# A change to a kernel

A Trainium2 kernel in raw Bass. Each change is traced through the code before it is run; then its result is given, and at the end why.

## The inputs

From the reference program:

~~~python
D_MODEL = 1024
BATCH = 1
SEQ = 1024
DEPTH = 1
DEC_BATCH = 8
DEC_SEQ = 4
PAST_LEN = 2048
PAGE_SIZE = 128
NORM_EPS = 1e-6
SSD_D_INNER = D_MODEL
SSD_HEAD_DIM = 64
SSD_N_HEADS = SSD_D_INNER // SSD_HEAD_DIM
SSD_N_GROUPS = 4
SSD_D_STATE = 128
SSD_CONV = 4
SSD_CHUNK = 128
SSD_CONV_DIM = SSD_D_INNER + 2 * SSD_N_GROUPS * SSD_D_STATE
ATT_WINDOWS = (128, 512, 2048)
ATT_DILATIONS = (1, 4, 16)
ATT_N_GROUPS = 3
ATT_HEADS = 8
ATT_HEAD_DIM = 64
ATT_WIDTH = ATT_HEADS * ATT_HEAD_DIM
ROPE_DIM = ATT_HEAD_DIM // 4
ROPE_THETA = 500000.0
MEM_LEN = 256
MEM_HEADS = 4
MEM_HEAD_DIM = 128
MEM_WIDTH = MEM_HEADS * MEM_HEAD_DIM
N_BRANCHES = 3
IN_SIZES = (SSD_D_INNER, SSD_CONV_DIM, SSD_N_HEADS, ATT_N_GROUPS * 3 * ATT_WIDTH, ATT_WIDTH, MEM_WIDTH, MEM_WIDTH, N_BRANCHES * D_MODEL)
D_IN_PROJ = sum(IN_SIZES)
NEG_INF = -1e30
kernel_name = 'hybrid_ssd_dilated_attn_decoder_step'
~~~

The reference program's inputs, by name, type and shape:

~~~text
x_prompt: float32 [1, 1024, 1024]
x_sample: float32 [8, 4, 1024]
mem_prompt: float32 [1, 256, 1024]
cache_win128_kv: float32 [8, 128, 2, 8, 64]
cache_win512_kv: float32 [8, 512, 2, 8, 64]
cache_win2048_kv: float32 [8, 2048, 2, 8, 64]
cache_mem_kv: float32 [8, 256, 2, 4, 128]
state_conv: float32 [8, 3, 2048]
state_ssm: float32 [8, 16, 64, 128]
norm_in_w: float32 [1024]
w_in: float32 [1024, 12304]
conv_w: float32 [4, 2048]
conv_b: float32 [2048]
dt_bias: float32 [16]
a_log: float32 [16]
d_skip: float32 [16]
ssd_norm_w: float32 [1024]
mem_norm_w: float32 [1024]
w_mem_kv: float32 [1024, 1024]
w_br_ssd: float32 [1024, 1024]
w_br_att: float32 [512, 1024]
w_br_mem: float32 [512, 1024]
w_out: float32 [1024, 1024]
norm_f_w: float32 [1024]
~~~

## The kernel

This version passes the check below. Parts that the changes do not touch are left out, as marked.

~~~python
from contextlib import ExitStack
import numpy as np
import concourse.bass as bass
from concourse import mybir
F32 = mybir.dt.float32
F32R = mybir.dt.float32r
ALU = mybir.AluOpType
ACT = mybir.ActivationFunctionType
AX = mybir.AxisListType.X
P = 128
D = 1024
KT8 = D // P
SEQ = 1024
NB = SEQ // P
BS, TS = 8, 4
NS = BS * TS
TOK = SEQ + NS
MEM = 256
HEADS, HD = 8, 64
AW = HEADS * HD
MH, MD = 4, 128
GROUPS = ((128, 1), (512, 4), (2048, 16))
NG = len(GROUPS)
# ... lines 24 to 33 left out
CW = 256
THIRD = TOK // 3
OROW = AW + 2 * HEADS
# ... lines 37 to 40 left out
def constants():
    i = np.arange(P)
    ident = (i[:, None] == i[None, :]).astype(np.float32)
    neg = np.float32(-1e30)
    prev = np.where(i[None, :] >= i[:, None], np.float32(0), neg)
    diag = np.where(i[None, :] <= i[:, None], np.float32(0), neg)
# ... lines 47 to 65 left out
    old = np.where(i[None, :] >= t_of[:, None], np.float32(0), neg)
    new = []
    for half in range(2):
        b_of = 4 * half + i // 32
        kb, kt = np.arange(NS) // TS, np.arange(NS) % TS
        mine = kb[None, :] == b_of[:, None]
# ... lines 72 to 81 stand in the diff
    at, offset = {}, 0
    for name, a in parts.items():
        at[name] = (offset, offset + a.shape[1])
        offset += a.shape[1]
    return np.ascontiguousarray(np.concatenate(list(parts.values()), 1), dtype=np.float32), at
CONST, CONST_AT = constants()
NCONST = CONST.shape[1]
NAMES = ['x_prompt', 'x_sample', 'mem_prompt', 'cache_win128_kv', 'cache_win512_kv', 'cache_win2048_kv',
         'cache_mem_kv', 'state_conv', 'state_ssm', 'norm_in_w', 'w_in', 'conv_w', 'conv_b', 'dt_bias', 'a_log',
         'd_skip', 'ssd_norm_w', 'mem_norm_w', 'w_mem_kv', 'w_br_ssd', 'w_br_att', 'w_br_mem', 'w_out', 'norm_f_w']
# ... lines 92 to 97 stand in the diff
        chunks.append((kind, detail, src, col))
        return len(chunks) - 1
# ... lines 100 to 108 left out
        kind = chunks[n][0]
        if kind in ("mk", "mv"):
# ... lines 111 to 120 left out
    units = []
# ... lines 122 to 129 left out
    def heads_steps(qkv):
        steps, waiting = [], []
        for n in qkv:
            kind = chunks[n][0]
            for t in range(NB + 1):
                now = [waiting.pop(0)] if len(waiting) >= 3 or (kind == "v" and waiting) else []
# ... lines 136 to 140 left out
    def around(todo, steps):
        groups = []
        for i in range(len(todo) + 1):
            cur, old = todo[i:i + 1], todo[i - 1:i] if i else []
# ... lines 145 to 176 left out
    for g in range(NG):
        for h in range(2):
# ... lines 179 to 182 left out
            todo = [unit("att", g, b, h) for b in range(NB)]
    sched += beside(todo, take(N_TAIL_FILL))
    sets = []
    for b in range(BS):
        for t in range(TS):
# ... lines 188 to 193 stand in the diff
            steps += [[s] for s in project(n) + [("split", n)]]
        return steps
    steps = gate_steps(N_SAMPLE_FILL)
    side = [[]] * 7
# ... lines 198 to 203 left out
    for n, x in enumerate(sets):
        group.append(("skey", n))
        weight += 1
        if weight >= 4:
# ... lines 208 to 218 stand in the diff
        core.append([("ssd", c, 0)] + ([("ssd", c - 1, 5)] if c else []))
        core += [[("ssd", c, 1)], [("ssd", c, 2)]]
        core.append(([("ssd", c - 1, 6)] if c else []) + [("ssd", c, 3)])
        core.append([("ssd", c, 4)])
# ... lines 223 to 256 left out
    for s in [s for s in sched if s[0] == "split"]:
# ... lines 258 to 266 stand in the diff
    for s in sched:
# ... lines 268 to 279 left out
        kind, detail = chunks[n][0], chunks[n][1]
# ... lines 281 to 301 left out
    for c, k in enumerate(slot_stores):
        row = list(stored_before[-1])
# ... lines 304 to 334 left out
    with ExitStack() as ctx:
        def sem(name):
            return ctx.enter_context(nc.semaphore(name))
        def sb(stack, name, shape, dt=F32):
            return stack.enter_context(nc.sbuf_tensor(name, shape, dt))
# ... lines 340 to 349 left out
        bank = [ctx.enter_context(nc.psum_tensor(f"bank{i}", [P, 512], F32)) for i in range(8)]
        con = sb(ctx, "con", [P, NCONST])
        def table(name):
            a, b = CONST_AT[name]
            return con[:, a:b]
# ... lines 355 to 360 left out
        stage = ExitStack()
        rows = sb(stage, "rows", [P, 4, CW])
        fraw_a = sb(stage, "fraw_a", [P, 3 + SEQ + BS * (TS + 3)])
        soft = sb(stage, "soft", [P, 2, 4, CW])
        softT = sb(stage, "softT", [P, 2, 4, 2, P])
        obuf = sb(stage, "obuf", [P, 2, OROW])
        nmax = sb(stage, "nmax", [P, 2, 4])
        mstat = sb(stage, "mstat", [P, 2, 12])
        wdt_raw = sb(stage, "wdt_raw", [P, KT8, SH])
        wdt_hi = sb(stage, "wdt_hi", [P, KT8, SH], F32R)
        wdt_lo = sb(stage, "wdt_lo", [P, KT8, SH], F32R)
        convw = sb(stage, "convw", [P, 80])
# ... lines 373 to 378 stand in the diff
        zt = sb(stage, "zt", [P, D])
        btok = sb(stage, "btok", [P, SG * SN])
        CBm = sb(stage, "CBm", [P, SG, P])
        acc0 = sb(stage, "acc0", [P, TOK])
        stage.close()
        stage = ExitStack()
        yBh = sb(stage, "y_s_hi", [P, KT8, TOK], F32R)
        stage.close()
        stage = ExitStack()
        orows = sb(stage, "orows", [P, NB + 1, D])
        stage.close()
        stage = ExitStack()
# ... lines 391 to 396 left out
        area = ExitStack()
# ... lines 398 to 405 left out
        area = ExitStack()
# ... lines 407 to 411 left out
        area = ExitStack()
# ... lines 413 to 416 left out
        area = ExitStack()
# ... lines 418 to 420 left out
        mtmp = sb(area, "mtmp", [P, AW])
        mst = sb(area, "mst", [P, 2, AW])
        mw = sb(area, "mw", [P, 128])
        area.close()
# ... lines 425 to 446 stand in the diff
        xdt = sb(area, "xdt", [P, D])
# ... lines 448 to 458 left out
        area = ExitStack()
# ... lines 460 to 464 left out
        area.close()
        area = ExitStack()
        normf = sb(area, "normf", [P, D])
        osq = sb(area, "osq", [P, D])
# ... lines 469 to 482 stand in the diff
        xres = acc1[:, 0:4 * CW].rearrange("p (s c) -> p s c", s=4)
# ... lines 484 to 543 left out
        def perm_pairs(i, buf, spare):
            at = range(KT8) if i % 2 == 0 else range(KT8 - 1, -1, -1)
# ... lines 546 to 608 left out
        norms_before, turns_before, scored_before, nn, nt, ns = {}, {}, {}, 0, 0, 0
# ... lines 610 to 625 left out
        for o in range(o_count):
            a = max(a for a in o_use if o_use[a] == o)
            row = list(o_stores_before[-1])
# ... lines 629 to 660 left out
        s_kv = [sem(f"s_kv{i}") for i in range(6)]
# ... lines 662 to 676 left out
        s_g2 = sem("s_g2")
# ... lines 678 to 685 stand in the diff
        s_qsh = sem("s_qsh")
# ... lines 687 to 689 left out
        s_kr = sem("s_kr")
        s_od = sem("s_od")
        s_oT = sem("s_oT")
# ... lines 693 to 699 left out
        s_so = sem("s_so")
        s_sost = sem("s_sost")
        s_sp = sem("s_sp")
        s_spz = sem("s_spz")
        s_sqc = sem("s_sqc")
        s_sqt = sem("s_sqt")
        s_sv = sem("s_sv")
        s_sx = sem("s_sx")
        s_szt = sem("s_szt")
# ... lines 709 to 715 stand in the diff
        s_zt = sem("s_zt")
# ... lines 717 to 735 left out
        for n, (kind, b, g, t) in enumerate(sets):
# ... lines 737 to 743 left out
        def keys_evicted(eng, v):
            if on_act[v]:
                eng.wait_ge(s_skA, sum(on_act[:v + 1]))
            else:
                eng.wait_ge(s_skD, v + 1 - sum(on_act[:v + 1]))
        dt_cols = fraw_a[0:SH, 3:3 + TOK]
        def fraw_of(c):
# ... lines 751 to 758 stand in the diff
            return (Lflat if b % 2 == 0 else xflat)[0:NS, 512:1024]
# ... lines 760 to 791 left out
        def wait_row_stores(eng, s):
            for i in range(4):
                eng.wait_ge(s_row[i], 16 * stored_before[slots_before[s]][i])
            for i in range(2):
                eng.wait_ge(s_ost[i], 16 * o_stores_before[-1][i])
# ... lines 797 to 819 left out
        def _(sp):
# ... lines 821 to 825 left out
            for s in sched:
# ... lines 827 to 858 left out
                elif s[0] == "sprep":
                    g = s[1]
                    src = qkv_s[:, :, 3 * AW * g:3 * AW * g + 3 * AW].rearrange("a n (j c) -> a n j c", j=3)
                    if g:
                        sp.wait_ge(s_sqt, g)
                        if g == 2:
# ... lines 865 to 877 stand in the diff
                            sp.dma_start(mq[:, h, :], featT[FT_QMEM + h, :, SEQ:]).then_inc(s_spz, 16)
                            sp.dma_start(mzs[:, h, :], featT[FT_ZMEM + h, :, SEQ:]).then_inc(s_spz, 16)
                        sp.dma_start(zas[0:NS, :], zarow[SEQ:]).then_inc(s_spz, 16)
# ... lines 881 to 887 stand in the diff
                            sp.wait_ge(s_km, key_prod[old][0] + 1)
# ... lines 889 to 895 stand in the diff
                        cache = io[("cache_win128_kv", "cache_win512_kv", "cache_win2048_kv")[g]][b]
                        if g:
                            cache = cache.rearrange("(n r) s h d -> r n s h d", r=GROUPS[g][1])[t]
                        src = cache[:, kv].rearrange("n h d -> n (h d)")
                    sp.dma_start(kvring[:, q % NRING, :], src).then_inc(s_kv[q % NRING], 16)
# ... lines 901 to 981 left out
        def _(pool):
# ... lines 983 to 990 left out
            for s in sched:
                if s[0] == "tok":
# ... lines 993 to 1004 left out
                    else:
# ... lines 1006 to 1021 left out
                        elif t == NB:
                            g, half = detail
                            j = "qkv".index(kind)
                            c0 = (g * 3 + j) * AW + CW * half
# ... lines 1026 to 1048 left out
                elif s[0] == "pv":
# ... lines 1050 to 1056 left out
                    else:
# ... lines 1058 to 1066 left out
                        for p0, np_, dst in dsts:
                            pool.dma_start(dst, obuf[p0:p0 + np_, o % 2, 0:HROW]).then_inc(s_ost[o % 2], 16)
# ... lines 1069 to 1073 left out
                elif s[0] == "sprep":
                    g = s[1]
# ... lines 1076 to 1082 stand in the diff
                    for i in range(2):
                        pool.dma_start(yT[8 + 4 * i:12 + 4 * i, :, SEQ:].rearrange("h p n -> p h n"), ysam[:, i, :, :]).then_inc(s_sost, 16)
# ... lines 1085 to 1143 left out
        def _(act):
            nchain = [0]
            def link(ins):
                nchain[0] += 1
                ins.then_inc(s_act, 1)
                act.wait_ge(s_act, nchain[0])
            def split_hi(n):
                act.wait_ge(s_w, 32 * (n + 1))
# ... lines 1152 to 1157 stand in the diff
                    m = P if i < 10 else NS
# ... lines 1159 to 1300 left out
                elif s[0] == "sprep":
# ... lines 1302 to 1307 left out
                    else:
                        act.activation(qS[0:NS, g - 1, :], qkS[:, 0, :], ACT.Copy).then_inc(s_qsh, 1)
                    act.wait_ge(s_snp, g + 1)
                    act.activation(sTn[:, g, :], bank[7][0:NS, 0:256], ACT.Copy).then_inc(s_snc, 1)
                elif s[0] == "skey" and s[1] in turn_no and on_act[turn_no[s[1]]]:
# ... lines 1313 to 1316 left out
                    act.activation(kset[:, v % 2, :, :], bank[5 + v % 2][:, :].rearrange("p (i n) -> p i n", i=4), ACT.Copy).then_inc(s_skA, 1)
                elif s == ("ssoft", 0):
# ... lines 1319 to 1328 stand in the diff
                    act.activation(mrow, mrow, ACT.Exp, bias=sstat[:, 9:10], scale=MD ** -0.5,
# ... lines 1330 to 1343 stand in the diff
                    act.activation(hrow[:, 1, :], hrow[:, 1, :], ACT.Exp).then_inc(s_s0a, 1)
# ... lines 1345 to 1354 left out
                elif s[0] == "ya":
# ... lines 1356 to 1359 left out
                    act.activation(yAh[:, k, :], ya_slot(k), ACT.Copy).then_inc(s_yah, 1)
                elif s[0] == "yb":
                    k = s[1]
                    at = k % 3
                    act.wait_ge(s_kv[at], kv_loads(at) + 16 * len(range(at, KT8, 3)) + 16 * (k // 3 + 1))
                    if k == 6:
                        act.wait_ge(s_p1st[0], 16 * KT8 // 2)
                    act.activation(yBh[:, k, :], yb_slot(k), ACT.Copy).then_inc(s_yah, 1)
                elif s[0] == "ssd":
                    _, c, q = s
                    m = P if c < NB else NS
# ... lines 1371 to 1377 stand in the diff
                        act.activation(xtok[0:m, 0:512], bank[3][0:m, :], ACT.Copy)
                        act.activation(xtok[0:m, 512:D], bank[4][0:m, :], ACT.Copy).then_inc(s_dxt, 1)
                        act.wait_ge(s_db, c + 1)
                        act.activation(btok[0:m, :], bank[5][0:m, :], ACT.Copy).then_inc(s_dbt, 1)
# ... lines 1382 to 1414 left out
                elif s[0] == "ssd_sb":
# ... lines 1416 to 1420 left out
                    act.activation(sprev(b)[:, 512:D], bank[4][:, :], ACT.Copy).then_inc(s_ec, 1)
                elif s[0] == "ssd_st":
                    act.wait_ge(s_eo, BS)
                    act.activation(yoT[:, :, :], bank[7][:, 0:KT8 * NS].rearrange("p (i n) -> p i n", i=KT8), ACT.Copy).then_inc(s_ec, 1)
                elif s[0] == "p1" and s[4] == 0:
                    ft = chunks[s[1]][1] + s[2]
                    act.wait_ge(s_g1[s[3]], 16 * (ft + 1))
                    if FT_GATE + 8 * (s[3] + 1) + ft in raw_gates:
# ... lines 1429 to 1435 stand in the diff
                    _, n, f, j = s
# ... lines 1437 to 1442 left out
                    act.activation(mTh[:, ft, THIRD * j:THIRD * j + THIRD], yraw2[:, THIRD * j:THIRD * j + THIRD], ACT.Copy).then_inc(s_mh, 1)
# ... lines 1444 to 1453 left out
        def _(dve):
            nchain = [0]
            def link(ins):
                nchain[0] += 1
                ins.then_inc(s_dve, 1)
                dve.wait_ge(s_dve, nchain[0])
            def split_lo(n):
# ... lines 1461 to 1466 stand in the diff
                dve.wait_ge(s_km, x + 1)
                dve.tensor_reduce(sT[:, g, 8 * tok:8 * tok + 8], prod[:, x % 2, :].rearrange("p (h d) -> p h d", h=HEADS),
                                  AX, ALU.add).then_inc(s_kr, 1)
# ... lines 1470 to 1472 left out
            for s in sched:
# ... lines 1474 to 1506 left out
                elif s[0] == "tok" and chunks[s[1]][0] in ("q", "k"):
# ... lines 1508 to 1512 left out
                    at = 3 * NB if t == NB else g * NB + t
# ... lines 1514 to 1673 left out
                elif s[0] == "sprep":
                    g = s[1]
                    if g == 0:
                        dve.wait_ge(s_mgt, NB)
                        for i in range(2):
# ... lines 1679 to 1687 stand in the diff
                        dve.wait_ge(s_qsh, g)
                        dve.tensor_tensor(qS[NS:2 * NS, g - 1, :], qkS[:, 0, :], qS[0:NS, g - 1, :].bitcast(F32), ALU.subtract).then_inc(s_qsl, 1)
# ... lines 1690 to 1692 left out
                elif s[0] == "skey" and s[1] in key_prod:
                    n = s[1]
                    x = key_prod[n][0]
                    dve.wait_ge(s_kv[n % NRING], 16 * (n // NRING + 1))
                    dve.wait_ge(s_qb, x + 1)
                    if x >= 2:
                        dve.wait_ge(s_kr, x - 1)
                    dve.tensor_tensor(prod[:, x % 2, :], kvring[:, n % NRING, :], bank[3 + x % 4][:, :], ALU.mult).then_inc(s_km, 1)
                    if x >= 1:
                        sum_heads(x - 1)
                    if x == n_prods - 1:
                        sum_heads(x)
                elif s[0] == "skey" and s[1] in turn_no and not on_act[turn_no[s[1]]]:
                    v = turn_no[s[1]]
                    dve.wait_ge(s_skt, v + 1)
                    if v >= 2:
                        dve.wait_ge(s_sks, v - 1)
                    dve.tensor_copy(kset[:, v % 2, :, :], bank[5 + v % 2][:, :].rearrange("p (i n) -> p i n", i=4)).then_inc(s_skD, 1)
                elif s == ("ssoft", 0):
                    a, b_ = CONST_AT["old"]
# ... lines 1713 to 1776 stand in the diff
                    dve.wait_ge(s_s0a, 1)
                    dve.wait_ge(s_dte, 3)
                    bc = lambda i: hrow[:, i, :].unsqueeze(1).broadcast_to([P, 9, SH])
# ... lines 1780 to 1784 left out
                    dve.tensor_scalar(sc[:, 7, :], sc[:, 9, :], 1.0, None, ALU.add).then_inc(s_s0, 1)
# ... lines 1786 to 1972 left out
        def _(pe):
# ... lines 1974 to 1994 left out
            for s in sched:
# ... lines 1996 to 2158 left out
                elif s[0] == "sprep":
# ... lines 2160 to 2168 left out
                    for j in range(2):
                        for i in range(4):
                            c0 = P * j + NS * i
# ... lines 2172 to 2180 left out
                elif s[0] == "skey" and s[1] in key_prod:
                    x, g, tok = key_prod[s[1]]
# ... lines 2183 to 2215 left out
                elif s == ("ssoft", 0):
                    pe.wait_ge(s_sa, 1)
                    pe.wait_ge(s_kr, n_prods)
                    for half in range(2):
# ... lines 2220 to 2275 stand in the diff
                    pe.wait_ge(s_so, 1)
                    dA = sc[:, 1, :]
                    pe.matmul(bank[6][:, 0:P], table("upper"), dA[:, 0:P], start=True, stop=True)
                    pe.matmul(bank[6][0:NS, P:144], table("upper_s")[0:NS, :], dA[0:NS, P:], start=True, stop=True)
# ... lines 2280 to 2284 left out
                elif s[0] in ("p1", "p2", "out"):
# ... lines 2286 to 2302 left out
                    if s[0] == "out":
                        t = s[2]
                        m = P if t < NB else NS
                        c0 = P * t
# ... lines 2307 to 2419 left out
                elif s[0] == "ssd_sy":
                    pe.wait_ge(s_ec, BS + 1)
                    for i in range(8):
                        ins = pe.transpose(bank[3 + i // 4][0:NS, P * (i % 4):P * (i % 4) + P], yoT[:, i, :], ident)
# ... lines 2424 to 2433 stand in the diff
def kernel(**inputs):
# ... lines 2435 to 2445 left out
~~~

## The check

Each version is built for the chip and then run in the instruction-level simulator with its race detector on. The run must end, and the outputs must be finite and agree with the reference within bounds. A version can fail by a data race, a semaphore race, a deadlock, NaN or inf, wrong values, a read of memory that it has not written, or a refusal by the build. The simulator fills memory that was never written with NaN and refuses most reads of bytes that still belong to an earlier tile. The race detector takes semaphore waits and drains, with what follows from them, as order. Queue order serves between TensorE's matmuls and transposes, except in the row-tile case below; on another engine it does not order a compute instruction's write after an earlier compute instruction's read, whatever the distance. It also counts as data races, when nothing orders them, two engines on one PSUM bank and 32-partition quadrant, reads included; two matmuls from different row tiles of one tiling mode into one bank and quadrant; and two Pool instructions in which different Q7 cores both read or both write the same 16 partitions, the cores being counted from each operand's start partition. A wait on an engine's compute instruction covers its earlier compute instructions. Most reads of SBUF or PSUM bytes last written under another tensor's name are refused, padding included.

## Change 1, to the kernel above

~~~diff
--- before.py
+++ after.py
@@ -72,10 +72,8 @@
         new.append(np.where(mine & (kt[None, :] <= t_of[:, None]), np.float32(0), neg))
         new.append(np.where(mine & (kt[None, :] == t_of[:, None]), np.float32(0), neg))
     eq = lambda x, n: (x[:, None] == np.arange(n)[None, :]).astype(np.float32)
-    r32 = i % 32
-    live = (r32 < TS * MH)[:, None]
-    head_att, tok_att = eq(i % HEADS, HEADS), eq(i // HEADS, NS // 2)
-    head_mem, tok_mem = eq(r32 % MH, MH) * live, eq(TS * (i // 32) + r32 // MH, NS // 2) * live
+    head_att, tok_att = eq(i % HEADS, HEADS), eq(TS * (i // 64) + i // HEADS % TS, NS // 4)
+    head_mem, tok_mem = eq(i % MH, MH), eq(TS * (i // 32) + i % 16 // MH, NS // 2)
     parts = dict(ident=ident, prev=prev, diag=diag, two=two, upper=upper, rope=rope, upper_s=upper_s,
                  same_b=same_b, same_s=same_s, ones=ones, old=old, new=np.concatenate(new, 1),
                  head_att=head_att, tok_att=tok_att, head_mem=head_mem, tok_mem=tok_mem)
@@ -92,6 +90,8 @@
 N_MEM_FILL, N_TAIL_FILL, N_SAMPLE_FILL = 8, 2, 9
 PASSES = ((1, 4),)
 PASS_AT = {1: 0}
+def last_part(y):
+    return 2 * y + 1 if y < BS // 2 else 4 * y - BS // 2 - 1
 def plan():
     chunks, sched = [], []
     def chunk(kind, detail, src, col):
@@ -188,6 +188,11 @@
             sets += [("att", b, g, t) for g in (1, 2)]
     sets += [("att", b, 0, None) for b in range(BS)]
     sets += [("mem", b, k, None) for b in range(BS) for k in range(MEM // P)]
+    values = []
+    for b in range(BS):
+        values += [("att", b, g, t) for t in range(TS) for g in (1, 2)] + [("att", b, 0, None)]
+    values += [("mem", b, k, None) for b in range(BS) for k in range(MEM // P)]
+    part_end = [9 * b + 8 for b in range(BS)] + [9 * BS + 2 * b + 1 for b in range(BS)]
     def gate_steps(k):
         steps = []
         for n in take(k):
@@ -208,11 +213,15 @@
             side.append(group)
             group, weight = [], 0
     side += [group + [("skey", len(sets))], [("ssoft", 0)], [], [], [("ssoft", 1)], [], [], [("ssoft", 2)], [], []]
-    sval = [("sval", n) for n in range(len(sets))]
-    side += [sval[i:i + 11] for i in range(0, len(sval), 11)]
+    sval = []
+    for n in range(len(values)):
+        sval.append([("sval", n)])
+        sval[-1] += [("sod", x) for x in range(2 * BS) if part_end[x] + 2 == n]
+        sval[-1] += [("soT", y) for y in range(5) if part_end[last_part(y)] + 5 == n]
+    side += [sum(sval[i:i + 8], []) for i in range(0, len(sval), 8)]
     sched += spread(side, steps)
     steps = gate_steps(1)
-    for i, x in enumerate([[("sout", 0)], [("sout", 1)], [("sout", 2)], [], [("ssd_setup",)], [("tail",)], [("ssd_dA",)]]):
+    for i, x in enumerate([[("sod", 15)], [("soT", 5)], [("sout", 2)], [], [("ssd_setup",)], [("tail",)], [("ssd_dA",)]]):
         sched += x + steps[i]
     core = []
     for c in range(NB):
@@ -258,9 +267,9 @@
         i = sched.index(s)
         later = [k for k in range(i + 1, min(i + 16, len(sched))) if sched[k][0] == "pv" or sched[k][0] == "ssd" and sched[k][2] == 3]
         sched.insert((later[0] if later else i) + 1, ("low", s[1]))
-    return chunks, sched, units, sets
+    return chunks, sched, units, sets, values, part_end
 def build_program(nc, io, outs):
-    chunks, sched, units, sets = plan()
+    chunks, sched, units, sets, values, part_end = plan()
     n_chunks = len(chunks)
     order = {}
     kinds = {}
@@ -373,6 +382,13 @@
         cstate = sb(stage, "cstate", [P, 16, 24])
         stage.close()
         stage = ExitStack()
+        rows_r = sb(stage, "rows_r", [P, 4 * CW], F32R)
+        sb(stage, "below_soft_r", [P, 3 + SEQ + BS * (TS + 3)])
+        soft_r = sb(stage, "soft_r", [P, 2, 4 * CW], F32R)
+        turned_r = sb(stage, "turned_r", [P, 2 * 4 * 2 * P], F32R)
+        obuf_r = sb(stage, "obuf_r", [P, 2 * OROW], F32R)
+        stage.close()
+        stage = ExitStack()
         Lm = sb(stage, "Lm", [P, SH, P])
         xc = sb(stage, "xc", [P, 16, P])
         state = sb(stage, "state", [P, D])
@@ -425,22 +441,31 @@
         NRING = 6
         area = ExitStack()
         sumrow = sb(area, "sumrow", [P, NG * 256 + 2 * NG * (P + NS)])
-        pT = sb(area, "pT", [P, 2, P])
+        sb(area, "pad_s", [P, 2 * P])
         qbd = sb(area, "qbd", [P, NG, 4, NS, 2])
         kTs = sb(area, "kTs", [P, NG, 4, NS])
         qS = sb(area, "q_s", [2 * NS, NG - 1, AW], F32R)
-        sb(area, "spare", [P, 4 * AW])
+        pm_late = sb(area, "pm_late", [P, 4 * AW])
         unit_r = sb(area, "unit_r", [2 * NS, NS], F32R)
         ysam = sb(area, "ysam", [P, 2, 4, NS])
         zas = sb(area, "zas", [NS, AW])
-        vS = sb(area, "vS", [NS, NG, AW])
+        vS = sb(area, "vS", [NG * NS, 3, AW])
         qkS = sb(area, "qkS", [NS, 2, AW])
         kvring = sb(area, "kvring", [P, NRING, AW])
         mq = sb(area, "mq", [P, MH, NS])
         mzs = sb(area, "mzs", [P, MH, NS])
         sT = sumrow[:, 0:NG * 256].rearrange("p (g n) -> p g n", g=NG)
-        srow = sumrow[:, NG * 256:].rearrange("p (h g n) -> p h g n", h=2, g=NG)
-        slow = sumrow[0:NS, 0:3 * AW].rearrange("p (j c) -> p j c", j=3)
+        srow = sumrow[:, NG * 256:].rearrange("p (h n) -> p h n", h=2)
+        slow = sumrow[0:NS, 0:2 * AW].rearrange("p (j c) -> p j c", j=2)
+        area.close()
+        area = ExitStack()
+        v_low = sb(area, "v_low", [P, 3, AW], F32R)
+        sb(area, "above_v_low", [P, NG * 256 + 2 * NG * (P + NS) + 2 * P - 3 * AW])
+        v_high = sb(area, "v_high", [P, 4, AW], F32R)
+        sb(area, "above_v_high", [P, 128])
+        pm_late_r = sb(area, "pm_late_r", [P, 4 * AW], F32R)
+        sb(area, "above_pm_late", [P, NS + 8 * NS + AW])
+        vS_r = sb(area, "vS_r", [NG * NS, 3, AW], F32R)
         area.close()
         area = ExitStack()
         xtok = sb(area, "xtok", [P, D])
@@ -469,14 +494,17 @@
         area.close()
         mS = soft[:, 0, 0, :]
         mrow = soft[:, 0, 1, :]
-        mP = soft[:, 1, 2:4, :].rearrange("p a n -> p (a n)").rearrange("p (k b r) -> p k b r", k=2, b=BS)
-        zT = soft[:, 1, 0, 0:P].rearrange("p (i n) -> p i n", i=4)
+        mP = soft_r[:, 1, 2 * CW:].rearrange("p (k b r) -> p k b r", k=2, b=BS)
+        pT = soft_r[:, 1, 0:2 * CW].rearrange("p (b r) -> p b r", b=BS)
+        zT = soft[:, 0, 2, 0:P].rearrange("p (i n) -> p i n", i=4)
+        odiag = [soft[:, 0, 0:2, :].rearrange("p a n -> p (a n)"), obuf[:, :, :].rearrange("p a c -> p (a c)")[:, AW:2 * AW]]
+        v_last = obuf_r[:, 0:AW]
         turned_rows = softT[:, :, :, :, :].rearrange("p s h k n -> p (s h k n)")
         kset = turned_rows[:, 0:1024].rearrange("p (s i n) -> p s i n", s=2, i=4)
         prod = turned_rows[:, 1024:2048].rearrange("p (s c) -> p s c", s=2)
-        pTm = turned_rows.rearrange("p (g b t r) -> p g b t r", g=2, b=BS, t=TS)
+        pTm = [x.rearrange("p (g b t r) -> p g b t r", g=2, b=4, t=TS) for x in (turned_r[:, :], pm_late_r[:, :])]
         sTn = obuf[0:NS, :, :].rearrange("p a c -> p (a c)")[:, 0:NG * 256].rearrange("p (g n) -> p g n", g=NG)
-        pTn = rows[0:NS, :, :].rearrange("p a c -> p (a c)")[:, 0:NG * 256].rearrange("p (g s n) -> p g s n", g=NG, s=2)
+        pTn = rows_r[0:NG * NS, 0:AW].rearrange("p (b r) -> p b r", b=BS)
         sstat = soft[:, 0, 3, 0:16]
         stage.close()
         yAh, yAl, mTh, mTl, gate1 = hTh, hTl, hTh, hTl, fstage
@@ -678,8 +706,8 @@
         s_s0a = sem("s_s0a")
         s_add = sem("s_add")
         s_sa = sem("s_sa")
-        s_sb1 = sem("s_sb1")
-        s_sb2 = sem("s_sb2")
+        s_sb = sem("s_sb")
+        s_vh = sem("s_vh")
         s_sc5 = sem("s_sc5")
         s_sc6 = sem("s_sc6")
         s_skA = sem("s_skA")
@@ -709,7 +737,7 @@
         s_tl = sem("s_tl")
         s_tle = sem("s_tle")
         s_tls = sem("s_tls")
-        s_tlt = sem("s_tlt")
+        s_vl = sem("s_vl")
         s_xc = sem("s_xc")
         s_xr = [sem(f"s_xr{i}") for i in range(4)]
         s_y = sem("s_y")
@@ -751,8 +779,14 @@
             return fraw_a if c % 2 == 0 else fraw_b
         def kv_loads(i):
             return 16 * len(range(i, 2 * len(sets), NRING))
-        def odiag(j):
-            return turned_rows[:, AW * j:AW * j + AW]
+        def v_hi(n):
+            return v_high[:, n % 4, :]
+        def v_lo(n):
+            return v_low[:, n % 4, :] if n % 4 < 3 else v_last
+        def part_bank(x):
+            return bank[4 + x % 4]
+        def turned_with(x):
+            return x // 2 if x < BS else BS // 2 + (x - BS) // 4
         def prev_slot(b):
             return yst[:, :, :] if b % 2 else xflat[:, D:2 * D].rearrange("p (i n) -> p i n", i=8)
         def btb(b):
@@ -865,13 +899,14 @@
                             sp.wait_ge(s_qsl, 1)
                         sp.wait_ge(s_sost, 32 * g)
                     sp.dma_start(qkS[:, :, :], src[0, :, 0:2, :]).then_inc(s_sp, 16)
-                    sp.dma_start(vS[:, g, :], src[0, :, 2, :]).then_inc(s_sp, 16)
+                    for part in range(2):
+                        sp.dma_start(vS[NS * g:NS * g + NS, 2 * part, :], src[part, :, 2, :]).then_inc(s_sp, 16)
                     if g == 0:
                         sp.wait_ge(s_mgt, NB)
                         sp.wait_ge(s_mgd, NB)
                         for i in range(2):
                             sp.wait_ge(s_mgs[i], 16 * 4)
-                    sp.dma_start(slow, src[1]).then_inc(s_sp, 16)
+                    sp.dma_start(slow, src[1, :, 0:2, :]).then_inc(s_sp, 16)
                     if g == 0:
                         qz_stored(sp)
                         for h in range(MH):
@@ -881,7 +916,7 @@
                 elif s[0] in ("skey", "sval") and s[1] < len(sets):
                     q = s[1] + (len(sets) if s[0] == "sval" else 0)
                     kv = int(s[0] == "sval")
-                    kind, b, g, t = sets[s[1]]
+                    kind, b, g, t = (values if kv else sets)[s[1]]
                     if q >= NRING:
                         old = q - NRING
                         if old in key_prod:
@@ -889,7 +924,7 @@
                         elif old < len(sets):
                             sp.wait_ge(s_skt, turn_no[old] + 1)
                         else:
-                            sp.wait_ge(s_sv, old - len(sets) + 1)
+                            sp.wait_ge(s_vl, old - len(sets) + 2)
                     if kind == "mem":
                         src = io["cache_mem_kv"][b, P * g:P * g + P, kv].rearrange("n h d -> n (h d)")
                     else:
@@ -1076,7 +1111,7 @@
                     pool.wait_ge(s_add, g + 1)
                     out = outs[8 + g].rearrange("b t s h d -> (b t) s (h d)")
                     pool.dma_start(out[:, 0, :], qkS[:, 1, :]).then_inc(s_sost, 16)
-                    pool.dma_start(out[:, 1, :], vS[:, g, :]).then_inc(s_sost, 16)
+                    pool.dma_start(out[:, 1, :], vS[NS * g:NS * g + NS, 0, :]).then_inc(s_sost, 16)
                 elif s == ("sout", 2):
                     wait_part1_stores(pool)
                     pool.wait_ge(s_so, 1)
@@ -1152,6 +1187,12 @@
                 if n >= 2:
                     act.wait_ge(s_pj, chunk_end[n - 2])
                 act.activation(w_hi[:, n % 2, :, :], w_raw[:, :, :], ACT.Copy).then_inc(s_whi, 1)
+            def value_hi(n):
+                q = len(sets) + n
+                act.wait_ge(s_kv[q % NRING], 16 * (q // NRING + 1))
+                if n >= 4:
+                    act.wait_ge(s_sv, n - 3)
+                act.activation(v_hi(n), kvring[:, q % NRING, :], ACT.Copy).then_inc(s_vh, 1)
             for s in sched:
                 if s[0] == "norm_a":
                     i = s[1]
@@ -1319,10 +1360,11 @@
                     act.wait_ge(s_sks, n_turns)
                     act.activation(sT[:, 0, :], bank[7][:, 256:512], ACT.Copy)
                     act.activation(mS, bank[7][:, 0:256], ACT.Copy).then_inc(s_sa, 1)
+                    act.activation(vS_r[:, 1, :], vS[:, 0, :], ACT.Copy).then_inc(s_vh, 1)
                 elif s == ("ssoft", 1):
                     for half in range(2):
                         act.wait_ge(s_sm, half + 1)
-                        row = srow[:, half, :, :].rearrange("p g n -> p (g n)")
+                        row = srow[:, half, :]
                         act.activation(row, row, ACT.Exp, bias=sstat[:, 2 + half:3 + half], scale=HD ** -0.5,
                                        accum_out=sstat[:, 4 + half:5 + half]).then_inc(s_sx, 1)
                     act.wait_ge(s_sm, 3)
@@ -1330,14 +1372,23 @@
                                    accum_out=sstat[:, 10:11]).then_inc(s_sx, 1)
                 elif s == ("ssoft", 2):
                     for half in range(2):
-                        act.wait_ge(s_sb2, half + 1)
+                        act.wait_ge(s_sb, 3 + half + 1)
                         if half == 0:
                             act.wait_ge(s_kr, n_prods + 1)
-                        ins = act.activation(pT[:, half, :], bank[5 + half][:, 0:P], ACT.Copy)
+                            wait_row_stores(act, s)
+                        hb = slice(4 * half, 4 * half + 4)
+                        act.activation(pT[:, hb, 0:32], bank[5 + half][:, 0:P].rearrange("p (b r) -> p b r", b=4), ACT.Copy)
+                        act.activation(pTn[:, hb, 0:32], bank[3 + half][0:NG * NS, 0:P].rearrange("p (b r) -> p b r", b=4), ACT.Copy)
                         for t in range(TS):
                             src = bank[5 + half][:, P:3 * P].rearrange("p (g b r) -> p g b r", g=2, b=4)[:, :, :, 8 * t:8 * t + 8]
-                            ins = act.activation(pTm[:, :, 4 * half:4 * half + 4, t, 8 * t:8 * t + 8], src, ACT.Copy)
+                            ins = act.activation(pTm[half][:, :, :, t, 8 * t:8 * t + 8], src, ACT.Copy)
                         ins.then_inc(s_sc5, 1)
+                    act.wait_ge(s_sb, 6)
+                    act.activation(mP[:, :, :, 0:16], bank[7][:, 256:512].rearrange("p (k b r) -> p k b r", k=2, b=BS), ACT.Copy).then_inc(s_sc5, 1)
+                    for n in range(3):
+                        value_hi(n)
+                elif s[0] == "sval" and s[1] + 3 < len(values):
+                    value_hi(s[1] + 3)
                 elif s[0] == "ssd_setup":
                     late_free(act)
                     act.wait_ge(s_cv, 16 * 9)
@@ -1371,7 +1422,7 @@
                     if q == 0:
                         act.wait_ge(s_dt, c + 1)
                         if c == 0:
-                            act.wait_ge(s_tlt, 1)
+                            act.wait_ge(s_szt, 2)
                         else:
                             act.wait_ge(s_dyd, c)
                             act.wait_ge(s_ds, 2 * c)
@@ -1429,7 +1480,7 @@
                         act.activation(gate1[:, s[3], :], gate1[:, s[3], :], ACT.Sigmoid).then_inc(s_gs, 1)
                 elif s[0] == "tail":
                     late_free(act)
-                    act.wait_ge(s_tlt, 1)
+                    act.wait_ge(s_szt, 2)
                     for i in range(4):
                         act.activation(Lflat[0:35, 512 * i:512 * i + 512], bank[3 + i][0:35, :], ACT.Copy).then_inc(s_tle, 1)
                 elif s[0] == "p2":
@@ -1461,6 +1512,10 @@
                 dve.wait_ge(s_whi, n + 1)
                 dve.tensor_tensor(w_lo[:, n % 2, :, :], w_raw[:, :, :], w_hi[:, n % 2, :, :].bitcast(F32),
                                   ALU.subtract).then_inc(s_wlo, 1)
+            def value_lo(n):
+                q = len(sets) + n
+                dve.wait_ge(s_vh, n + 2)
+                dve.tensor_tensor(v_lo(n), kvring[:, q % NRING, :], v_hi(n).bitcast(F32), ALU.subtract).then_inc(s_vl, 1)
             where = [(g, tok) for _, g, tok in key_prod.values()]
             def sum_heads(x):
                 g, tok = where[x]
@@ -1679,9 +1734,10 @@
                             dve.wait_ge(s_mgs[i], 16 * 4)
                         dve.wait_ge(s_mgd, NB)
                         link(dve.memset(qbd[:, :, :, :, :], 0.0))
-                    dve.wait_ge(s_sp, 48 * (g + 1))
+                    dve.wait_ge(s_sp, 64 * (g + 1))
                     dve.tensor_tensor(qkS[:, :, :], qkS[:, :, :], slow[:, 0:2, :], ALU.add)
-                    dve.tensor_tensor(vS[:, g, :], vS[:, g, :], slow[:, 2, :], ALU.add).then_inc(s_add, 1)
+                    new = vS[NS * g:NS * g + NS, :, :]
+                    dve.tensor_tensor(new[:, 0, :], new[:, 0, :], new[:, 2, :], ALU.add).then_inc(s_add, 1)
                     dve.wait_ge(s_sqt, g + 1)
                     q = bank[5][:, 0:128].rearrange("p (i n) -> p i n", i=4)
                     if g:
@@ -1713,64 +1769,82 @@
                     n0 = CONST_AT["new"][0]
                     dve.wait_ge(s_sks, n_turns)
                     dve.wait_ge(s_kr, n_prods)
+                    dve.memset(pm_late[:, :], 0.0)
                     dve.memset(turned_rows, 0.0).then_inc(s_kr, 1)
                     for half in range(2):
-                        row = srow[:, half, :, :]
-                        dve.wait_ge(s_sb1, half + 1)
+                        flat = srow[:, half, :]
+                        was = flat[:, 0:NG * P].rearrange("p (g n) -> p g n", g=NG)
+                        now = flat[:, NG * P:].rearrange("p (g n) -> p g n", g=NG)
+                        dve.wait_ge(s_sb, half + 1)
                         old = bank[3 + half][:, 0:384].rearrange("p (g n) -> p g n", g=NG)
                         new = bank[3 + half][:, 384:480].rearrange("p (g n) -> p g n", g=NG)
                         m0 = con[:, n0 + 64 * half:n0 + 64 * half + NS]
                         m1 = con[:, n0 + 64 * half + NS:n0 + 64 * half + 2 * NS]
-                        dve.tensor_tensor(row[:, 0, 0:P], old[:, 0, :], con[:, a:b_], ALU.add)
-                        dve.tensor_copy(row[:, 1:3, 0:P], old[:, 1:3, :])
-                        dve.tensor_tensor(row[:, 0, P:], new[:, 0, :], m0, ALU.add)
-                        link(dve.tensor_tensor(row[:, 1:3, P:], new[:, 1:3, :], m1.unsqueeze(1).broadcast_to([P, 2, NS]), ALU.add))
-                        flat = row.rearrange("p g n -> p (g n)")
+                        dve.tensor_tensor(was[:, 0, :], old[:, 0, :], con[:, a:b_], ALU.add)
+                        dve.tensor_copy(was[:, 1:3, :], old[:, 1:3, :])
+                        dve.tensor_tensor(now[:, 0, :], new[:, 0, :], m0, ALU.add)
+                        link(dve.tensor_tensor(now[:, 1:3, :], new[:, 1:3, :], m1.unsqueeze(1).broadcast_to([P, 2, NS]), ALU.add))
                         link(dve.tensor_reduce(sstat[:, half:half + 1], flat, AX, ALU.max))
                         dve.tensor_scalar(sstat[:, 2 + half:3 + half], sstat[:, half:half + 1], -(HD ** -0.5), None, ALU.mult).then_inc(s_sm, 1)
-                    dve.wait_ge(s_sb1, 3)
+                    dve.wait_ge(s_sb, 3)
                     link(dve.tensor_copy(mrow, bank[7][:, 256:512]))
                     link(dve.tensor_reduce(sstat[:, 8:9], mrow, AX, ALU.max))
                     dve.tensor_scalar(sstat[:, 9:10], sstat[:, 8:9], -(MD ** -0.5), None, ALU.mult).then_inc(s_sm, 1)
                 elif s == ("ssoft", 1):
                     for half in range(2):
-                        flat = srow[:, half, :, :].rearrange("p g n -> p (g n)")
+                        flat = srow[:, half, :]
                         dve.wait_ge(s_sx, half + 1)
                         link(dve.reciprocal(sstat[:, 6 + half:7 + half], sstat[:, 4 + half:5 + half]))
                         dve.tensor_scalar(flat, flat, sstat[:, 6 + half:7 + half], None, ALU.mult).then_inc(s_sn, 1)
                     dve.wait_ge(s_sx, 3)
                     link(dve.reciprocal(sstat[:, 11:12], sstat[:, 10:11]))
                     dve.tensor_scalar(mrow, mrow, sstat[:, 11:12], None, ALU.mult).then_inc(s_sn, 1)
-                    link(dve.memset(mP, 0.0))
                 elif s == ("ssoft", 2):
+                    dve.wait_ge(s_vh, 1)
+                    dve.tensor_tensor(vS_r[:, 2, :], vS[:, 0, :], vS_r[:, 1, :].bitcast(F32), ALU.subtract).then_inc(s_vl, 1)
                     for half in range(2):
-                        dve.wait_ge(s_sb2, half + 1)
-                        if half == 0:
-                            wait_row_stores(dve, s)
-                        dve.tensor_copy(pTn[:, :, half, :], bank[3 + half][0:NS, 0:384].rearrange("p (g n) -> p g n", g=NG)).then_inc(s_sc6, 1)
-                    dve.wait_ge(s_sb2, 3)
-                    dve.tensor_copy(mP[:, :, :, 0:TS * MH], bank[7][:, 256:512].rearrange("p (k b r) -> p k b r", k=2, b=BS)).then_inc(s_sc6, 1)
-                elif s[0] == "sout":
-                    if s[1] == 0:
-                        dve.wait_ge(s_szt, 1)
-                        dve.wait_ge(s_spz, 16 * 9)
-                        dve.tensor_copy(zT, bank[7][:, 256:384].rearrange("p (i n) -> p i n", i=4))
-                        dve.wait_ge(s_sv, len(sets))
-                    if s[1] < 2:
-                        half = s[1]
-                        for j, (o, name, nh) in enumerate(((bank[3 + half], "head_att", HEADS), (bank[5 + half], "head_mem", MH))):
-                            m = table(name).unsqueeze(2).broadcast_to([P, nh, AW // nh])
-                            if half:
-                                dve.wait_ge(s_oT, 1 + j)
-                            dve.tensor_tensor(odiag(j).rearrange("p (h d) -> p h d", h=nh), o[:, :].rearrange("p (h d) -> p h d", h=nh),
-                                              m, ALU.mult).then_inc(s_od, 1)
-                        continue
-                    dve.wait_ge(s_oT, 4)
-                    o = bank[7][:, 0:256].rearrange("p (j s i n) -> p j s i n", j=2, s=2, i=4)
+                        dve.wait_ge(s_sc5, half + 1)
+                        hb = slice(4 * half, 4 * half + 4)
+                        src = bank[5 + half][:, 0:P].rearrange("p (b r) -> p b r", b=4)
+                        dve.tensor_tensor(pT[:, hb, 32:64], src, pT[:, hb, 0:32].bitcast(F32), ALU.subtract)
+                        src = bank[3 + half][0:NG * NS, 0:P].rearrange("p (b r) -> p b r", b=4)
+                        dve.tensor_tensor(pTn[:, hb, 32:64], src, pTn[:, hb, 0:32].bitcast(F32), ALU.subtract)
+                        for t in range(TS):
+                            src = bank[5 + half][:, P:3 * P].rearrange("p (g b r) -> p g b r", g=2, b=4)[:, :, :, 8 * t:8 * t + 8]
+                            ins = dve.tensor_tensor(pTm[half][:, :, :, t, 32 + 8 * t:40 + 8 * t], src,
+                                                    pTm[half][:, :, :, t, 8 * t:8 * t + 8].bitcast(F32), ALU.subtract)
+                        ins.then_inc(s_sc6, 1)
+                    dve.wait_ge(s_sc5, 3)
+                    dve.tensor_tensor(mP[:, :, :, 16:32], bank[7][:, 256:512].rearrange("p (k b r) -> p k b r", k=2, b=BS),
+                                      mP[:, :, :, 0:16].bitcast(F32), ALU.subtract).then_inc(s_sc6, 1)
+                    for n in range(3):
+                        value_lo(n)
+                elif s[0] == "sval" and s[1] + 3 < len(values):
+                    value_lo(s[1] + 3)
+                elif s[0] == "sod":
+                    x = s[1]
+                    y = turned_with(x)
+                    nh, name, n, at = (HEADS, "head_att", 64, x % 2) if x < BS else (MH, "head_mem", 32, x % 4)
+                    dve.wait_ge(s_sv, part_end[x] + 1)
+                    if y >= 2:
+                        dve.wait_ge(s_oT, y - 1)
+                    dve.tensor_tensor(odiag[y % 2][n * at:n * at + n, :].rearrange("p (h d) -> p h d", h=nh),
+                                      part_bank(x)[0:n, :].rearrange("p (h d) -> p h d", h=nh),
+                                      table(name)[0:n, :].unsqueeze(2).broadcast_to([n, nh, AW // nh]), ALU.mult).then_inc(s_od, 1)
+                elif s == ("soT", 1):
+                    dve.wait_ge(s_szt, 1)
+                    dve.tensor_copy(zT, bank[3][:, 256:384].rearrange("p (i n) -> p i n", i=4))
+                elif s == ("sout", 2):
+                    dve.wait_ge(s_oT, 6)
+                    dve.wait_ge(s_spz, 16 * 9)
+                    for i in range(4):
+                        o = bank[3][:, 0:256].rearrange("p (j c i n) -> p j c i n", j=2, i=4, n=8)
+                        dve.tensor_tensor(ysam[:, 0, i, :].rearrange("p (c n) -> p c n", c=4), o[:, 0, :, i, :],
+                                          zT[:, i, :].rearrange("p (c n) -> p c n", c=4), ALU.mult)
                     for half in range(2):
                         ns = slice(16 * half, 16 * half + 16)
-                        dve.tensor_tensor(ysam[:, 0, :, ns], o[:, 0, half], zT[:, :, ns], ALU.mult)
-                        ins = dve.tensor_tensor(ysam[:, 1, :, ns], o[:, 1, half], mzs[:, :, ns], ALU.mult)
+                        o = bank[3][:, 128 + 64 * half:192 + 64 * half].rearrange("p (i n) -> p i n", i=4)
+                        ins = dve.tensor_tensor(ysam[:, 1, :, ns], o, mzs[:, :, ns], ALU.mult)
                     ins.then_inc(s_so, 1)
                 elif s[0] == "ssd_setup":
                     late_free(dve)
@@ -2220,56 +2294,58 @@
                         for g in range(NG):
                             pe.transpose(bank[3 + half][:, P * g:P * g + P], sT[:, g, P * half:P * half + P], ident)
                             ins = pe.transpose(bank[3 + half][:, 384 + NS * g:384 + NS * g + NS], sTn[:, g, P * half:P * half + P], ident[0:NS, 0:NS])
-                        ins.then_inc(s_sb1, 1)
+                        ins.then_inc(s_sb, 1)
                     for k in range(2):
                         ins = pe.transpose(bank[7][:, 256 + P * k:256 + P * k + P], mS[:, P * k:P * k + P], ident)
-                    ins.then_inc(s_sb1, 1)
+                    ins.then_inc(s_sb, 1)
                 elif s == ("ssoft", 2):
                     for half in range(2):
                         pe.wait_ge(s_sn, half + 1)
                         for g in range(NG):
-                            pe.transpose(bank[5 + half][:, P * g:P * g + P], srow[:, half, g, 0:P], ident)
-                            ins = pe.transpose(bank[3 + half][0:NS, P * g:P * g + P], srow[:, half, g, P:], ident)
-                        ins.then_inc(s_sb2, 1)
+                            pe.transpose(bank[5 + half][:, P * g:P * g + P], srow[:, half, P * g:P * g + P], ident)
+                        pe.transpose(bank[3 + half][0:NG * NS, 0:P], srow[:, half, NG * P:], ident).then_inc(s_sb, 1)
                     pe.wait_ge(s_sn, 3)
                     for k in range(2):
                         ins = pe.transpose(bank[7][:, 256 + P * k:256 + P * k + P], mrow[:, P * k:P * k + P], ident)
-                    ins.then_inc(s_sb2, 1)
+                    ins.then_inc(s_sb, 1)
                 elif s[0] == "sval":
                     n = s[1]
-                    q = len(sets) + n
-                    kind, b, g, t = sets[n]
+                    kind, b, g, t = values[n]
                     if n == 0:
-                        pe.wait_ge(s_sc5, 2)
+                        pe.wait_ge(s_sc5, 3)
                         pe.wait_ge(s_sc6, 3)
-                    pe.wait_ge(s_kv[q % NRING], 16 * (q // NRING + 1))
-                    half, r0 = b // 4, 32 * (b % 4)
-                    first = g != 0 and sets[n - 1][:2] != (kind, b) if kind == "att" else g == 0
-                    final = g == (0 if kind == "att" else 1)
+                        pe.wait_ge(s_vl, 1)
+                    pe.wait_ge(s_vh, n + 2)
+                    x = b if kind == "att" else BS + b
+                    first, final = False, n == part_end[x]
+                    if n == part_end[x] - (8 if kind == "att" else 1) and x >= 4:
+                        pe.wait_ge(s_od, x - 3)
                     if kind == "att":
-                        out = bank[3 + half]
-                        if first and b % 4 == 0:
-                            for g2 in range(NG):
-                                pe.matmul(out[:, :], pTn[:, g2, half, :], vS[:, g2, :], start=(g2 == 0), stop=False, skip_group_check=True)
-                        p = pT[:, half, r0:r0 + 32] if g == 0 else pTm[:, g - 1, b, t, :]
-                        ins = pe.matmul(out[r0:r0 + 32, :], p, kvring[:, q % NRING, :], start=False, stop=final, skip_group_check=True)
-                    else:
-                        ins = pe.matmul(bank[5 + half][r0:r0 + 32, :], mP[:, g, b, :], kvring[:, q % NRING, :], start=first, stop=final,
-                                        skip_group_check=True)
-                    ins.then_inc(s_sv, 1)
-                elif s[0] == "sout":
-                    if s[1] == 0:
+                        out = part_bank(x)[0:64, :]
+                        if (g, t) == (1, 0):
+                            pe.matmul(out, pTn[:, b, :], vS_r[:, 1, :], start=True, stop=False)
+                            pe.matmul(out, pTn[:, b, :], vS_r[:, 2, :], start=False, stop=False)
+                        p = pT[:, b, :] if g == 0 else pTm[b // 4][:, g - 1, b % 4, t, :]
+                    else:
+                        first = g == 0
+                        out = part_bank(x)[0:32, :]
+                        p = mP[:, g, b, :]
+                    pe.matmul(out, p, v_hi(n), start=first, stop=False)
+                    pe.wait_ge(s_vl, n + 2)
+                    pe.matmul(out, p, v_lo(n), start=False, stop=final).then_inc(s_sv, 1)
+                elif s[0] == "soT":
+                    x = s[1]
+                    pe.wait_ge(s_od, last_part(x) + 1)
+                    tok = table("tok_att" if x < BS // 2 else "tok_mem")
+                    w = NS // 4 if x < BS // 2 else NS // 2
+                    c0 = 32 * x if x < BS // 2 else 128 + 64 * (x - BS // 2)
+                    for i in range(4):
+                        ins = pe.matmul(bank[3][:, c0 + w * i:c0 + w * i + w], odiag[x % 2][:, P * i:P * i + P], tok, start=True, stop=True)
+                    ins.then_inc(s_oT, 1)
+                    if x == 0:
                         for i in range(4):
-                            ins = pe.transpose(bank[7][:, 256 + NS * i:256 + NS * i + NS], zas[0:NS, P * i:P * i + P], ident[0:NS, 0:NS])
+                            ins = pe.transpose(bank[3][:, 256 + NS * i:256 + NS * i + NS], zas[0:NS, P * i:P * i + P], ident[0:NS, 0:NS])
                         ins.then_inc(s_szt, 1)
-                        continue
-                    half = s[1] - 1
-                    for j, name in enumerate(("tok_att", "tok_mem")):
-                        pe.wait_ge(s_od, 2 * half + j + 1)
-                        for i in range(4):
-                            c0 = 128 * j + 64 * half + 16 * i
-                            ins = pe.matmul(bank[7][:, c0:c0 + 16], odiag(j)[:, P * i:P * i + P], table(name), start=True, stop=True)
-                        ins.then_inc(s_oT, 1)
                 elif s[0] == "ssd_dA":
                     pe.wait_ge(s_s0, 3)
                     pe.wait_ge(s_tle, 4)
@@ -2424,10 +2500,10 @@
                     ins.then_inc(s_et, 1)
                 elif s[0] == "tail":
                     pe.wait_ge(s_tl, 16)
-                    pe.wait_ge(s_od, 4)
+                    pe.wait_ge(s_so, 1)
                     for f in range(16):
                         ins = pe.transpose(bank[3 + f // 4][0:35, P * (f % 4):P * (f % 4) + P], tails[:, f, :], ident)
-                    ins.then_inc(s_tlt, 1)
+                    ins.then_inc(s_szt, 1)
 OUTS = [(1, SEQ, D), (BS, TS, D), (1, 128, 2, HEADS, HD), (1, 512, 2, HEADS, HD), (1, SEQ, 2, HEADS, HD),
         (1, MEM, 2, MH, MD), (1, CONV - 1, CD), (1, SH, SP, SN), (BS, TS, 2, HEADS, HD), (BS, TS, 2, HEADS, HD),
         (BS, TS, 2, HEADS, HD), (BS, CONV - 1, CD), (BS, SH, SP, SN)]
~~~

### Trace

1. Hunks in order.
- The constants `tok_att`, `head_mem`, `tok_mem` get new values, with `tok_att` now 8 wide.
- `last_part` is added.
- `values` and `part_end` are added. `sod`/`soT` steps join the `sval` groups, and the tail list changes.
- `plan` returns six items.
- A new stage adds `rows_r`, `soft_r`, `turned_r`, `obuf_r` (F32R) over `rows`, `soft`, `softT`, `obuf`.
- In the area, `spare` becomes `pm_late`, `pT` becomes `pad_s`, and `vS` becomes [96, 3, 512]. A second area adds `v_low`, `v_high`, `pm_late_r`, `vS_r`.
- The views `mP`, `pT`, `zT`, `odiag`, `v_last`, `pTm`, `pTn` move.
- Semaphores `s_sb`, `s_vh`, `s_vl` are added, and `s_szt` absorbs `s_tlt`.
- SP: the `vS` loads and the ring wait change. Pool: the `vS` source changes.
- ACT: `value_hi`, the `vS_r` copy, and the copies of turned probabilities.
- DVE: `value_lo`, memsets, residuals, `sod`, the `zT` copy and the final products.
- PE: transposes, `sval` into banks 4 to 7, `soT` into bank 3, and the tail.

2. Do the overlays line up? `v_low` is 1536 elements and its filler is 768+960+256-1536 = 448, so `v_high` starts at 1984, which is `sumrow` 1728 plus `pad_s` 256. `qbd`, `kTs`, `q_s` take 768+384+1024 = 2176, and `v_high` plus its filler take 2048+128 = 2176. Both `pm_late` names start at 4160. The 800 elements after it (32+256+512) match `above_pm_late`. In the stage, 1024, the `fraw_a` size, 2048, 2048 and 1056 match. The addresses agree.

3. Indices. `values` has 8*9+16 = 88 entries, as `sets` has 64+8+16. `part_end` is 8, 17, ..., 71, then 73, 75, ..., 87. `last_part` gives 1, 3, 5, 7, 11, 15. Part 14 ends at 85, so `("sod", 14)` comes after `sval` 87. Part 15 is placed by hand, and `soT` 4 lands at 79+5 = 84. Every part is scheduled once.

4. Can the value ring lock or be overwritten? `value_hi(3)` runs at `sval` 0 and needs no `s_sv`. `value_hi(4)` waits `s_sv` 1, which set 0 has given. At n = 40 the engines prepare value 43, waiting for `s_sv` 40. At the end, value 87 is prepared at step 84 with `s_sv` 84. `value_lo(n)` waits `s_vh` n+2, where the extra count is the `vS_r` copy, and inherits the slot release through ACT. SP waits `old - len(sets) + 2` on `s_vl`, exactly the count after that value's residual. The residual followed ACT's read of the ring, so the slot is free. No cycle appears.

5. Sample projections. SP issues q/k, two `vS` parts and `slow`, four DMAs, so `dve.wait_ge(s_sp, 64 * (g + 1))` is the full count. The addition uses two SBUF inputs with the same start partition, 32*g. ACT later writes `vS_r[:, 1, :]`, and DVE waits `s_vh` 1 before writing slot 2. PE waits `s_vh` 2 and `s_vl` 1, so both halves are ready. Left-out lines decide whether PE's `sprep` waits for `s_add`, so that part stays open.

6. Are the F32R left operands wholly written under the name PE reads? `pT` is [128, 8, 64]: ACT writes 0:32 and DVE 32:64, both in `soft_r`. `pTn` is covered likewise in `rows_r`. `mP` is 32 wide: 0:16 by ACT, 16:32 by DVE. Those three close.

7. The same question for `pTm`. Its views are `turned_r[:, :]` and `pm_late_r[:, :]`, each 2*4*4*64 = 2048 elements. The zeros come from `dve.memset(pm_late[:, :], 0.0)` and `dve.memset(turned_rows, 0.0)`, and `turned_rows` is a view of `softT`. For t = 0, ACT writes columns 0:8 and DVE 32:40. For t = 2 they write 16:24 and 48:56, for t = 3 24:32 and 56:64. Each 64-column block thus has 16 columns written under an `_r` name and 48 last written under `softT` or `pm_late`.

8. Who reads the other 48? `values[0]` is `("att", 0, 1, 0)`, so `p = pTm[b // 4][:, g - 1, b % 4, t, :]` is `turned_r` elements 0:64. The first product using it is `pe.matmul(out, p, v_hi(n), ...)` at `sval` 0. It reads columns 8:32 and 40:64, whose last writer is the memset under `softT`. No printed line rewrites them under `turned_r`. The check's rule refuses most reads of bytes last written under another tensor's name, padding included. The values would be zero, but ownership is wrong. The upper batches repeat this with `pm_late` and `pm_late_r`. This does not depend on the schedule, because `pe.wait_ge(s_sc5, 3)` and `pe.wait_ge(s_sc6, 3)` order the memset first.

9. PSUM for the parts. Part 0 uses bank 4, last read by ACT and DVE in `ssoft` 2, and the sc5/sc6 waits cover both. Part 4 starts at n = 36 and waits `s_od` 1. Part 8 starts at 72 and waits 5, part 15 starts at 86 and waits 12 (`sod` 11 follows `sval` 81). Bank reuse is ordered. Each att part opens with start=True over its own 64 partitions and each mem part over 32.

10. Bank 3 is shared by `soT` and the turned `zas`. PE does the transposes in `soT` 0 and increments `s_szt`. DVE reads `bank[3][:, 256:384]` only at `("soT", 1)`, after step 40. PE's own `soT` 1 waits just `s_od` 4, given by `sod` 3 at step 37, ahead of that copy on DVE. Does anything else order them? PE's work up to there needs `value_lo(40)`, also before the copy. The copy needs `s_szt` 1 and, by inheritance from value 43, only `s_sv` 40, while PE's `soT` 1 follows set 40. Nothing orders PE's columns 32:64 against DVE's read of 256:384. They share bank and quadrants, and the Trainium skill's PSUM page says different addresses in one bank and quadrant still collide. This is a second fault, a data race, reached some forty value steps later.

11. `odiag` reuse: `sod` 4 (y = 2) waits `s_oT` 1 before overwriting the first buffer, and `sod` 12 (y = 5) waits `s_oT` 4. Writes start at partitions 0/64 or 0/32/64/96, and the operands on the other side start at 0. The final product waits `s_oT` 6. The tail's transposes wait `s_so` 1 and raise `s_szt` to 2 behind the first increment on the same engine. These close.

12. Two faults remain: the zeros of `pTm` read under a foreign name at the first value product, and the unordered bank 3 accesses at `soT` 1. The first is met earlier, on every schedule. The forecast is a refused read at `sval` 0. If that read were admitted, the bank 3 race would be reported instead.

Verdict before the run: it reads memory that it has not written, or goes out of bounds (chance of passing: 4 in 100).

### Result

The version read memory that it had not written, or went out of bounds.

~~~text
RuntimeError: Attempt to read data for sbuf tensor turned_r (id: 28) accessed memory that's potentially conflicting with
  - softT (line 348, 
~~~

## Trying a fix

Steps 7 and 8 found it: `turned_r` (id 28) is the tensor read, `softT` the conflicting name, and 348 belongs to that second, cut line. Both `pTm` halves need zeros under their `_r` names. The unordered bank 3 copy of step 10 is mended too.

~~~diff
--- before.py
+++ after.py
@@ -1770,6 +1770,7 @@
                     dve.wait_ge(s_sks, n_turns)
                     dve.wait_ge(s_kr, n_prods)
-                    dve.memset(pm_late[:, :], 0.0)
-                    dve.memset(turned_rows, 0.0).then_inc(s_kr, 1)
+                    link(dve.memset(pm_late[:, :], 0.0))
+                    link(dve.tensor_copy(turned_r[:, :], pm_late[:, :]))
+                    dve.tensor_copy(pm_late_r[:, :], turned_r[:, :].bitcast(F32)).then_inc(s_kr, 1)
                     for half in range(2):
                         flat = srow[:, half, :]
@@ -1827,4 +1828,7 @@
                     nh, name, n, at = (HEADS, "head_att", 64, x % 2) if x < BS else (MH, "head_mem", 32, x % 4)
                     dve.wait_ge(s_sv, part_end[x] + 1)
+                    if x == last_part(1):
+                        dve.wait_ge(s_szt, 1)
+                        dve.tensor_copy(zT, bank[3][:, 256:384].rearrange("p (i n) -> p i n", i=4))
                     if y >= 2:
                         dve.wait_ge(s_oT, y - 1)
@@ -1832,7 +1836,4 @@
                                       part_bank(x)[0:n, :].rearrange("p (h d) -> p h d", h=nh),
                                       table(name)[0:n, :].unsqueeze(2).broadcast_to([n, nh, AW // nh]), ALU.mult).then_inc(s_od, 1)
-                elif s == ("soT", 1):
-                    dve.wait_ge(s_szt, 1)
-                    dve.tensor_copy(zT, bank[3][:, 256:384].rearrange("p (i n) -> p i n", i=4))
                 elif s == ("sout", 2):
                     dve.wait_ge(s_oT, 6)
~~~

The zeros now pass from `pm_late` into `turned_r` and then `pm_late_r`, each step linked, and the last still raises `s_kr` once. The `zT` copy precedes `sod` 3, whose `s_od` 4 gates PE's `soT` 1; `soT` 0 comes earlier, so `s_szt` 1 can arrive. The remaining risk is a fault hidden behind the refused read, likely in the lookahead of three values beside left-out steps, or in the untested numerical layout. That keeps the odds moderate. Chance of passing: 66 in 100.

The patched version passed the check.

The run confirms that the patched version passes, with both halves of `pTm` zeroed under the names that PE reads and the bank 3 race gone; it was not run on a chip. The patch cures both faults, though neither mend was tested alone. For the zeros it changes only the name under which they are written, which quiets the check: the bytes that PE reads hold zeros either way. The moved `zT` copy does change the order of the accesses to bank 3. It gives up direct zeroing: two linked steps and a second copy stand before `s_kr`. The lookahead risk, a guess at left-out steps, did not show.

## Why change 1 failed

The rule that decides the case is the check's: most reads of bytes last written under another tensor's name are refused, as this matmul's was. Before the change, `pTm` was itself a view of `turned_rows`, so its zeros and its reads had one name.

A chip would not be harmed by this fault. The old zeros lie in the bytes read, and ACT's `act.wait_ge(s_kr, n_prods + 1)` with PE's waits on `s_sc5` and `s_sc6` orders them first. The upper half, `pm_late` against `pm_late_r`, had the same fault but was not run that far.

The second fault falls under the check's PSUM rule: two engines on one bank and 32-partition quadrant need an order, reads included. Before the change the `zT` copy from bank 7 came ahead of the product that raised `s_od` to 1, and PE's later writes to that bank waited for it.

The trace in hindsight. The forecast named the refused read. Steps 7 and 8 decided it: 16 written columns out of 64, with the remaining 48 owned by `softT`.

The first result settles that foreign zeros are refused, but the run ended before step 10 could be tested. Recounted, that race stands: PE's `soT` 1 waits for `s_od` 4, from `sod` 3 at `sval` 37, while DVE copies `zT` from bank 3 at `sval` 40. The patched version does not have it, because the copy now precedes the product of `sod` 3 that raises `s_od` to 4. On a chip, PE writing and DVE reading one bank and quadrant together is a collision by the Trainium skill's PSUM page. Step 5 left the wait on `s_add` in PE's `sprep` open, resting on left-out lines; the patched version passed with those lines as they are.

To carry over. When a buffer gains a second name, such as an F32R alias, and is filled under it only in part, check under which name the remaining bytes were last written before any instruction reads them. When a PSUM read moves into a bank that PE writes again, check that the waits ahead of PE's write, with what follows from them, cover that read.
